# A change to a kernel

A Trainium2 kernel in raw Bass. Each change is traced through the code before it is run; then its result is given, and at the end why.

## The inputs

From the reference program:

~~~python
D_MODEL = 1024
BATCH = 1
SEQ = 512
DEPTH = 2
GRID_W = 64
EPS = 1e-6
Q_BLOCK = 128
ROPE_THETA = 10000.0
NEG_INF = -1e30
N_GROUPS = 4
GROUP_WIDTH = D_MODEL // N_GROUPS
MIX_WIDTH = N_GROUPS * GROUP_WIDTH
D_FF = 256 * ((8 * D_MODEL // 3 + 255) // 256)
NA_HEAD_DIM = 64
NA_HEADS = GROUP_WIDTH // NA_HEAD_DIM
NA_KH = 8
NA_KW = 16
MLA_HEADS = 4
MLA_V = GROUP_WIDTH // MLA_HEADS
MLA_NOPE = 64
MLA_ROPE = 32
MLA_Q_RANK = D_MODEL // 4
MLA_KV_RANK = D_MODEL // 8
DIFF_HEADS = 4
DIFF_V = GROUP_WIDTH // DIFF_HEADS
DIFF_QK = DIFF_V // 2
GQA_HEADS = 4
GQA_KV_HEADS = 2
GQA_DIM = GROUP_WIDTH // GQA_HEADS
T5_BUCKETS = 32
T5_MAX_DIST = 128
A_IN = 3 * NA_HEADS * NA_HEAD_DIM
B_IN = MLA_Q_RANK + MLA_KV_RANK + MLA_ROPE
C_IN = 3 * DIFF_HEADS * DIFF_V
D_IN = (GQA_HEADS + 2 * GQA_KV_HEADS) * GQA_DIM
IN_WIDTH = A_IN + B_IN + C_IN + D_IN
IN_SPLITS = [A_IN, A_IN + B_IN, A_IN + B_IN + C_IN]
DEPTH_2 = 1
D_MIX = D_MODEL
D_GROUP = D_MIX // 4
HEAD_DIM = 64
def setup_inputs(seed=0):
    out = dict(first_inputs(seed))
    for name, value in second_inputs(seed + 1).items():
        if name != "x":
            out[name + "_2"] = value
    return out
def setup_inputs(seed=0):
    import zlib
    import numpy as np
    out = dict(_drawn_inputs(seed))
    spreads = {}
    factors = {'na_q_norm': 2.801,
     'na_k_norm': 3.006,
     'mla_q_lat_norm': 3.06,
     'mla_q_norm': 3.273,
     'mla_k_norm': 2.911,
     'diff_q_norm': 3.804,
     'diff_k_norm': 3.815,
     'gqa_q_norm': 3.039,
     'b_forget_2': 46.28,
     'rwkv_w2_2': 8.0,
     'rwkv_a0_2': 4.501,
     'rwkv_a2_2': 4.441,
     'rwkv_ln_g_2': 5.867,
     'rwkv_ln_b_2': 8.0,
     'lru_conv_b_2': 4.053,
     'lru_b_a_2': 64.0,
     'lru_b_x_2': 50.524}
    for name, (base, spread) in spreads.items():
        noise = np.random.default_rng([zlib.crc32(name.encode()), seed]).standard_normal(out[name].shape)
        drawn = base * np.exp(spread * noise) if base else spread * noise
        out[name] = jnp.asarray(drawn.astype(out[name].dtype))
    for name, factor in factors.items():
        out[name] = (out[name] * factor).astype(out[name].dtype)
    return out
~~~

## The kernel

This version passes the check below. Parts that the changes do not touch are left out, as marked.

~~~python
from contextlib import ExitStack
import numpy as np
import concourse.bass as bass
from concourse import mybir
F32 = mybir.dt.float32
F32R = mybir.dt.float32r
ALU = mybir.AluOpType
ACT = mybir.ActivationFunctionType
AX = mybir.AxisListType
P = 128
D = 1024
S = 512
DEPTH = 2
# ... lines 14 to 20 left out
T = S // P
HEADS = 4
# ... lines 23 to 81 left out
MIXERS = ["na", "diff", "gqa", "mla"]
MIX_AT = {"na": 0, "mla": 1, "diff": 2, "gqa": 3}
MIX_END = {m: max(u for u, x in enumerate(UNITS) if x[0] == m) for m in MIXERS}
# ... lines 85 to 99 left out
TURNS = ([("na", t, None) for t in range(T)] + [("lat", t, EVERY * t) for t in range(T)] +
         [("diff", t, EVERY * (T + t)) for t in range(T)] + [("gqa", t, GQ_TURN + EVERY * t) for t in range(T)] +
         [("up", m, UP + EVERY * m) for m in range(2 * T)] + [("mla", m, ML_TURN + EVERY * m) for m in range(2 * T)] +
         [("y " + m, j, MIX_END[m] + GN_TURN) for m in MIXERS for j in range(2)])
TURNS.sort(key=lambda x: -1 if x[2] is None else x[2])
# ... lines 105 to 111 left out
assert all(len({TURNS[n][0] for n in x}) == 1 for at, x in TURNS_BY_STEP.items() if at is not None)
def nth(step, first, every, n):
    k, rest = divmod(step - first, every)
    return k if rest == 0 and 0 <= k < n else None
# ... lines 116 to 156 left out
N_CHUNK = S // CHUNK
# ... lines 158 to 162 left out
                  ("ln_g", G), ("ln_b", G), ("lora_w", G), ("w_a", P), ("w_x", P)):
    SMALL[_name] = sum(n for _, n in SMALL.values()), _n
N_SMALL_CONST = SMALL["ln_g"][0]
# ... lines 166 to 172 stand in the diff
          "key_root": 14, "decay_logs": 14, "decay_exps": 15, "key": 15, "beta": 16, "features": 17}
assert BESIDE["features"] < N_FOX + 2
def at_layer(l, per_layer, n):
    return l * per_layer + n
def build_program(nc, A, out):
    ctx = ExitStack()
    with ctx:
        place = [(nc.sbuf_base + 63) // 64 * 64]
        def sb(name, shape, dtype=F32, at=None):
            size = 4 * int(np.prod(shape[1:]))
            if at is None:
# ... lines 184 to 186 left out
        def sem(name):
            return ctx.enter_context(nc.semaphore(name))
# ... lines 189 to 244 left out
        bank = [ctx.enter_context(nc.psum_tensor(f"bank{b}", [P, S], F32)) for b in range(8)]
        SCORE, TURNED, MIXED, MISC = 0, 2, 4, 6
# ... lines 247 to 253 left out
        OPERAND_2 = DEPTH * 3 * KD
# ... lines 255 to 284 left out
        y_split = sem("y_split")
# ... lines 286 to 348 left out
        rw_r, rw_k, rw_v, rw_lora = rw_mix[:, 0:2], rw_mix[:, 2:4], rw_mix[:, 4:6], rw_mix[:, 6, :]
        rw_ld, rw_cum, rw_a, rw_kk = (tiles(work, 14 + 2 * j, 2) for j in range(4))
        rw_inv, rw_prev, rw_dec = (tiles(work, 2 * j, 2) for j in range(3))
        rw_alpha, rw_beta, rw_kappa = (tiles(t5_flat, 2 * j, 2) for j in range(3))
        rw_norm = rw_kappa
        rw_rho, rw_bonus, rw_key = rw_r, rw_cum, rw_ld
        states = wide[:, FQ_T * S:FQ_T * S + 3 * P].rearrange("p (z n) -> p z n", z=3)
        tail = t5_flat[:, 6 * S:6 * S + 2 * N_CHUNK].rearrange("p (j g) -> p j g", j=2)
        bonus = t5_flat[:, 6 * S + 2 * N_CHUNK:6 * S + 2 * N_CHUNK + T * HEADS].rearrange("p (t h) -> p t h", t=T)
        v_tok, alpha_tok, beta_tok = (tokens(work, 2 * j) for j in range(3))
        kappa_tok, y_tok, y_sq = (tokens(work, 14 + 2 * j) for j in range(3))
# ... lines 360 to 383 left out
        fox_taken = sem("fox_taken")
# ... lines 385 to 387 left out
        turn2_copied = sem("turn2_copied")
# ... lines 389 to 412 left out
        kk_least = sem("kk_least")
        kk_root = sem("kk_root")
        decay_logs = sem("decay_logs")
# ... lines 416 to 421 stand in the diff
        level_u = [sem(f"level_u{par}") for par in range(2)]
        level_u_ready = [sem(f"level_u_ready{par}") for par in range(2)]
        level_done = [sem(f"level_done{par}") for par in range(2)]
# ... lines 425 to 460 left out
        def _(sp):
# ... lines 462 to 500 left out
            with sp.Fori(0, DEPTH) as l:
# ... lines 502 to 511 left out
            def load_columns2(n, w, pieces):
                load_columns(DEPTH, n, w, pieces)
            for n, pieces in enumerate(IN2_PANELS):
                if n == 2:
                    sp.wait_ge(x_ready, 4 * DEPTH + 1)
# ... lines 517 to 532 left out
        def _(pool):
# ... lines 534 to 543 left out
            with pool.Fori(0, DEPTH) as l:
# ... lines 545 to 556 left out
            add_squares(4 * DEPTH)
        @block.tensor
        def _(pe):
# ... lines 560 to 567 left out
            def root_sums(n, spread_too=True):
                pe.wait_ge(ones_ready, 1)
                pe.wait_ge(sq_added, (n + 1) * (KD - 1))
                for t in range(T):
                    last = pe.matmul(bank[MISC][:, t:t + 1], sq_sum[:, t * P:(t + 1) * P], ones[:, 0:1], start=True, stop=True)
                last.then_inc(ssq_ready, 1)
                pe.wait_ge(diag_ready, n + 1)
                if spread_too:
                    for t in range(T):
                        cut = slice(t * P, (t + 1) * P)
                        last = pe.matmul(bank[MISC + 1][:, cut], ones[:, :], diag[:, cut], start=True, stop=True)
                    last.then_inc(spread_done, 1)
                else:
                    pe.nop().then_inc(spread_done, 1)
            def product(to, left, right, n, ready=None, hid=None):
                for k in range(n):
                    if ready is not None:
                        pe.wait_ge(h_ready, ready + k + 1)
                    if hid is not None and k in (0, n - 1):
# ... lines 587 to 591 left out
            def h_parts(cut=slice(None)):
                return [lambda k, x=x: x[:, k, cut] for x in (h_hi, h_lo)]
            def w_parts(i, k, n, cut, a=0):
                return [lambda k_, x=x: x[:, k_, cut] for x in parts(i, k, n, a)]
            def split(l, i, more=0):
                pe.wait_ge(split_ready[i % 2], used(l, i, more) + 2)
            def gate_up(l, i, b, g, more=0, ready=None):
                split(l, i, more)
                pe.wait_ge(pair_free, g + 1)
                for j in range(2):
                    last = product(bank[2 * b + j][:, :], w_parts(i, KD, P, slice(None), j * D), h_parts(), KD,
                                   ready if j == 0 else None)
                last.then_inc(gate_up_done, 1)
            def down(l, i, b, d, hid_count, more=0):
                split(l, i, more)
                pe.wait_ge(down_added, d + 1)
                product(bank[MIXED + b][:, :], w_parts(i, KH, P, slice(None)),
# ... lines 609 to 627 left out
            def project(l):
                for n, (a, w) in enumerate(IN_CHUNKS):
# ... lines 630 to 634 left out
                    for t in range(T):
# ... lines 636 to 638 left out
                        product(bank[m % 4][:, 0:w], h_parts(slice(t * P, (t + 1) * P)), w_parts(i, KD, w, slice(None)), KD,
# ... lines 640 to 642 left out
            def turn(l, n):
                kind, t, _ = TURNS[n]
                if n >= 2:
                    freed, count = turns_freed(n - 2)
                    pe.wait_ge({"turn": turn_copied, "up": up_copied, "y": y_split}[freed],
                               at_layer(l, {"turn": N_TP, "up": 2 * T, "y": 2 * len(MIXERS)}[freed], count))
                b = bank[MISC + n % 2]
# ... lines 650 to 661 left out
                else:
                    mixer = MIXERS.index(kind[2:])
                    pe.wait_ge(gn_scaled, at_layer(l, len(MIXERS), mixer + 1))
# ... lines 665 to 679 left out
            def operands(mixer, h, i):
                cut = slice(i * P, (i + 1) * P)
# ... lines 682 to 689 left out
                return qk_T[b:b + n, q, cut], qk_T[b:b + n, k, :]
# ... lines 691 to 694 left out
            def attention(l):
                pe.wait_ge(proj_copied, at_layer(l, N_PROJ, N_PROJ))
                for step in range(N_U + GN_COPY):
# ... lines 698 to 719 left out
                    if step - 3 in OUTPUTS:
# ... lines 721 to 725 left out
                        for t in range(T):
                            last = pe.matmul(bank[MIXED + v % 2][:, 0:HD], probsT[:, v % 2, t * P:(t + 1) * P],
# ... lines 728 to 731 left out
            def project_out(l, first, split_all, done, added, count):
                pe.wait_ge(y_split, split_all)
                for c in range(D // PW):
                    split(l, first + c)
                    for j in range(PW // P):
# ... lines 737 to 739 left out
                        product(bank[d % 4][:, :], w_parts(first + c, KD, PW, slice(j * P, (j + 1) * P)), h_parts(), KD)\
                            .then_inc(done, 1)
            with pe.Fori(0, DEPTH) as l:
# ... lines 743 to 745 left out
                project_out(l, PAN_OUT, at_layer(l, 2 * len(MIXERS), 2 * len(MIXERS)), out_done, out_added,
# ... lines 747 to 749 left out
            def project2():
                for m, (n, kind, at, t) in enumerate(IN2_STEPS):
                    if t == 0:
                        split(DEPTH, n)
# ... lines 754 to 759 left out
                    if kind == "tok":
                        last = product(bank[m % 4][:, 0:G], h_parts(slice(t * P, (t + 1) * P)),
                                       w_parts(n, KD, G, slice(None)), KD, ready)
                    else:
                        last = product(bank[m % 4][:, :], w_parts(n, KD, P if kind == "lora" else G,
                                                                  slice(t * P, (t + 1) * P)), h_parts(), KD, ready)
                    last.then_inc(in2_done, 1)
                    if m == 3:
# ... lines 768 to 777 stand in the diff
            def lru_gate_products(ct):
                if ct:
                    pe.wait_ge(lru_acts, 1)
                else:
                    pe.wait_ge(lru_conv, 1)
                for g, name in enumerate(("w_a", "w_x")):
                    for par in range(2):
                        rows_ = slice(par * HD, (par + 1) * HD)
                        last = pe.matmul(bank[MISC + g][rows_, :], small(name)[rows_, ct * HD:(ct + 1) * HD],
                                         lru_xc[rows_, ct, :], start=True, stop=True)
                last.then_inc(lru_gates, 1)
            def rwkv_rates(ct):
# ... lines 790 to 794 left out
                cut = slice(ct * P, (ct + 1) * P)
                for g in range(2):
                    rows_ = slice(g * RW_LORA, (g + 1) * RW_LORA)
                    last = pe.matmul(bank[MISC + g][:, :], small("lora_w")[rows_, cut], rw_lora[rows_, :],
                                     start=True, stop=True)
                last.then_inc(lora_up, 1)
            def rwkv_key_sums():
                pe.wait_ge(kk_sq, 1)
                pe.wait_ge(rates_ready, 2)
                for ct in range(2):
                    last = pe.matmul(bank[MISC + ct][:, :], small("head_ones"), rw_norm[:, ct, :], start=True, stop=True)
# ... lines 806 to 814 left out
            def fox():
# ... lines 816 to 818 left out
                for step in range(N_FOX + 2):
                    u = step
                    if u < N_FOX:
# ... lines 822 to 825 left out
                        b, cut = h % 2 * HD, slice(i * P, (i + 1) * P)
                        s = bank[SCORE + u % 2][:, 0:n]
                        pe.matmul(s, feat2[b:b + HD, FQ_T + h // 2, cut], feat2[b:b + HD, FK_T + h // 2, 0:n],
                                  start=True, stop=False)
                        pe.wait_ge(cum_ready, h + 1)
                        pe.matmul(s, cum_sel[:, h, cut], ones_wide[0:HEADS, 0:n], start=False, stop=False)
# ... lines 832 to 834 left out
                    if 0 <= u < N_FOX:
# ... lines 836 to 843 left out
                    if 0 <= u < N_FOX:
                        h, i = FOX_UNITS[u]
                        pe.wait_ge(fox_T, u + 1)
                        if u >= 2:
                            pe.wait_ge(fox_taken, u - 1)
                        for t in range(i + 1):
                            last = pe.matmul(bank[MIXED + u % 2][:, 0:HD], probsT[:, u % 2, t * P:(t + 1) * P],
                                             tok2[:, t, TOK_V + h * HD:TOK_V + (h + 1) * HD], start=(t == 0), stop=(t == i))
                        last.then_inc(fox_mix, 1)
                    beside_fox(step)
            def stick():
                pe.wait_ge(fox_taken, N_FOX)
                for step in range(N_FOX + 3):
                    u = step
                    if u < N_FOX:
                        h, i = FOX_UNITS[u]
                        n = (i + 1) * P
                        if u >= 2:
# ... lines 862 to 866 left out
                    if 0 <= u < N_FOX:
# ... lines 868 to 874 left out
                    u = step - 3
                    if 0 <= u < N_FOX:
                        h, i = FOX_UNITS[u]
                        pe.wait_ge(sb_T, u + 1)
                        if u >= 2:
                            pe.wait_ge(sb_taken, u - 1)
                        for t in range(i + 1):
                            last = pe.matmul(bank[MIXED + u % 2][:, 0:HD], probsT[:, u % 2, t * P:(t + 1) * P],
# ... lines 883 to 904 stand in the diff
                    cut = slice(c * P, (c + 1) * P)
                    if c:
                        pe.wait_ge(y_ready, c)
                    for par in range(2):
                        rows_ = slice(par * HD, (par + 1) * HD)
                        for b, right in ((par, rw_alpha), (2 + par, rw_rho)):
                            for j, left in enumerate((rw_beta, rw_kappa)):
                                for pair in range(2):
                                    o = (2 * j + pair) * P
# ... lines 914 to 919 stand in the diff
                            o = slice(q * P, (q + 1) * P)
                            last = pe.transpose(bank[LEVEL_U[par]][:, o], level_T[:, o], ident[:, :])
                        last.then_inc(level_u[par], 1)
# ... lines 923 to 927 left out
                    for v in range(1, LEVELS):
                        for par in range(2):
                            pe.wait_ge(inverse_ready[par], c * LEVELS + v)
                            for q in (2 * par, 2 * par + 1):
                                o = slice(q * P, (q + 1) * P)
                                last = pe.matmul(bank[LEVEL_U[par]][:, o], level_T[:, o], inverse[:, o], start=True, stop=True)
                            last.then_inc(level_u[par], 1)
                        for par in range(2):
                            pe.wait_ge(level_u_ready[par], c * (LEVELS - 1) + v)
                            for q in (2 * par, 2 * par + 1):
                                o = slice(q * P, (q + 1) * P)
# ... lines 939 to 955 left out
                    for half in range(2):
                        g = 2 * c + half
                        rows_ = slice(half * HD, (half + 1) * HD)
                        pe.wait_ge(wu_ready, c + 1)
                        pe.wait_ge(state_ready, g + 1)
                        for q in range(HEADS):
                            h, pair, par = head_of(q)
                            feat = slice(par * HD, (par + 1) * HD)
# ... lines 964 to 968 left out
                        for q in range(HEADS):
                            h, pair, par = head_of(q)
                            o = bank[0][par * HD:(par + 1) * HD, pair * HD:(pair + 1) * HD]
                            head = slice(h * HD, (h + 1) * HD)
# ... lines 973 to 975 left out
                    for q in range(HEADS):
                        h, pair, par = head_of(q)
                        head = slice(h * HD, (h + 1) * HD)
                        feat = slice(par * HD, (par + 1) * HD)
                        o = bank[2 + par][:, pair * HD:(pair + 1) * HD]
                        pe.matmul(o, pairs_r[:, par, (2 + pair) * P:(3 + pair) * P], v_tok[:, c, head], start=True, stop=False)
                        for half in range(2):
                            rows_ = slice(half * HD, (half + 1) * HD)
# ... lines 984 to 987 left out
                                      start=False, stop=False, skip_group_check=True)
                        last = pe.matmul(o, pairs_r[:, par, pair * P:(pair + 1) * P], sa_tok[:, q * HD:(q + 1) * HD],
                                         start=False, stop=True)
# ... lines 991 to 1004 stand in the diff
            pe.wait_ge(x_ready, 4 * DEPTH + 3)
            for t in range(T):
# ... lines 1007 to 1015 left out
        def _(act):
# ... lines 1017 to 1019 left out
            def norm_in(n, first=None, later=None):
                if first is None:
                    act.wait_ge(x_ready, n + 1)
                for k in range(KD):
                    if first is not None:
# ... lines 1025 to 1029 left out
                    if k == KD - 1 and later is not None:
# ... lines 1031 to 1051 left out
            def ffn(l, f):
                c = 0 if f == 1 else 2
                n_norm = at_layer(l, 4, c)
                for half in range(2):
# ... lines 1056 to 1058 left out
                    def tile(j, i, next_):
                        at = bass.ds(i * (2 * S) + j * S, S) if i is not None else slice(j * S, (j + 1) * S)
                        turn_ = 0 if i is None else i * 2
                        more = 0 if i is None else i
# ... lines 1063 to 1101 left out
            def out_splits(l, first, done, count, after):
                for c in range(D // PW + 2):
# ... lines 1104 to 1107 left out
                    elif after is not None and c == D // PW:
# ... lines 1109 to 1121 left out
            def turn_copy(l, n):
                kind, t, _ = TURNS[n]
                act.wait_ge(turned, at_layer(l, N_TURNED, n + 1))
                whole = bank[MISC + n % 2]
# ... lines 1126 to 1130 left out
                cut = slice(t * P, (t + 1) * P)
                if kind == "lat":
                    for j in range(2):
                        act.activation(lat_T[:, j, cut], b[:, j, :], ACT.Copy, scale=col("mla_q_lat_norm", j))
                    last = act.activation(lat_T[:, 2, cut], b[:, 2, :], ACT.Copy, scale=col("mla_kv_lat_norm"))
                elif kind == "gqa":
                    last = act.copy(qk_T[:, GQ_T:GQ_T + 3, cut], b[:, 0:3, :])
# ... lines 1138 to 1140 left out
                else:
                    o = NA_T if kind == "na" else DF_T
                    act.activation(qk_T[:, o:o + 2, cut], b[:, 0:2, :], ACT.Copy, scale=col(kind + "_q_norm"))
                    last = act.activation(qk_T[:, o + 2:o + 4, cut], b[:, 2:4, :], ACT.Copy, scale=col(kind + "_k_norm"))
                last.then_inc(turn_copied, 1)
            def attention(l):
                act.wait_ge(lam_dots, at_layer(l, 1, 1))
                act.activation(lam[:, 0:2], lam[:, 0:2], ACT.Exp).then_inc(lam_exps, 1)
                for step in range(N_U + GN_COPY + 1):
                    for n, mixer in enumerate(MIXERS):
                        if step == MIX_END[mixer] + GN_COPY:
                            for j in range(2):
                                m = turn_at("y " + mixer, j)
                                act.wait_ge(turned, at_layer(l, N_TURNED, m + 1))
                                act.activation(h_hi[:, 2 * MIX_AT[mixer] + j, :], bank[MISC + m % 2][:, :], ACT.Copy,
# ... lines 1156 to 1174 left out
                    if step == UP_END:
                        act.nop().then_inc(hi_ready[PAN_LAT % 2], 1)
# ... lines 1177 to 1179 left out
                    for n, mixer in enumerate(MIXERS):
                        if step == MIX_END[mixer] + GN_ROOT:
                            act.wait_ge(gn_mean, at_layer(l, len(MIXERS), n + 1))
# ... lines 1183 to 1185 left out
            with act.Fori(0, DEPTH) as l:
# ... lines 1187 to 1208 left out
            def project2():
                norm_root(4 * DEPTH)
                act.drain()
                for m, (n, kind, at, t) in enumerate(IN2_STEPS):
# ... lines 1213 to 1225 left out
                    if (m + 1 == N_IN2 or IN2_STEPS[m + 1][0] != n) and n + 2 < len(IN2_PANELS):
                        split(DEPTH, n + 2, in2_width(n + 2))
# ... lines 1228 to 1236 left out
            def lru_sigmoids(ct):
                act.wait_ge(lru_gates, ct + 1)
                act.activation(lru_r[:, ct, :], bank[MISC][:, :], ACT.Sigmoid, bias=col2("lru_b_a_2", ct))
                act.activation(lru_i[:, ct, :], bank[MISC + 1][:, :], ACT.Sigmoid, bias=col2("lru_b_x_2", ct))\
# ... lines 1241 to 1260 left out
            def rwkv_sigmoids(ct):
                act.wait_ge(lora_up, ct + 1)
                act.activation(rw_ld[:, ct, :], bank[MISC][:, :], ACT.Sigmoid, bias=col2("rwkv_w0_2", ct))
                act.activation(rw_a[:, ct, :], bank[MISC + 1][:, :], ACT.Sigmoid, bias=col2("rwkv_a0_2", ct))\
# ... lines 1265 to 1284 left out
            def fox():
                for step in range(N_FOX + 1):
                    u = step
                    if u < N_FOX:
# ... lines 1289 to 1302 left out
            def stick():
                for step in range(N_FOX + 2):
                    u = step
                    if u < N_FOX:
# ... lines 1307 to 1317 left out
                    if 0 <= u < N_FOX:
# ... lines 1319 to 1324 left out
                    if u >= 0:
                        n = (FOX_UNITS[u][1] + 1) * P
                        act.wait_ge(sb_turned, u + 1)
# ... lines 1328 to 1344 stand in the diff
                    act.wait_ge(fromv_done, c + 1)
                    act.copy(from_v, bank[7][:, 0:G]).then_inc(fromv_ready, 1)
                    for v in range(1, LEVELS):
                        for par in range(2):
                            o = slice(par * 2 * P, (par + 1) * 2 * P)
                            act.wait_ge(level_u[par], c * LEVELS + v + 1)
                            act.copy(level_U[:, o], bank[LEVEL_U[par]][:, o]).then_inc(level_u_ready[par], 1)
                    act.wait_ge(wu_done, c + 1)
                    act.copy(w_T, bank[4][:, 0:G])
                    act.copy(u_tok, bank[5][:, 0:G]).then_inc(wu_ready, 1)
                act.wait_ge(yn_mean, 1)
                inverse_root(gn_rs[:, :, :], gn_ms[:, :, :]).then_inc(yn_root, 1)
            norm_in(4 * DEPTH, OPERAND_2)
# ... lines 1358 to 1370 stand in the diff
        @block.vector
        def _(dve):
            dve.memset(ones[:, :], 1.0).then_inc(ones_ready, 1)
            dve.nop().then_inc(pair_free, 2)
            dve.nop().then_inc(down_added, 2)
            for s in range(2):
                dve.nop().then_inc(split_ready[s], 1)
# ... lines 1378 to 1382 left out
            dve.nop().then_inc(x_ready, 1)
# ... lines 1384 to 1396 left out
            def norm_in(first, gain=None, later=None):
                gained(first, 0, gain)
                for k in range(KD):
# ... lines 1400 to 1402 left out
                    if k == KD - 1 and later is not None:
# ... lines 1404 to 1411 left out
            def norm_root(n, spread_too=True):
                dve.wait_ge(ssq_ready, n + 1)
                dve.tensor_scalar(mean_sq[:, :], bank[MISC][:, 0:T], 1.0 / D, EPS, ALU.mult, ALU.add).then_inc(mean_ready, 1)
# ... lines 1415 to 1418 left out
                if spread_too:
                    dve.wait_ge(spread_done, n + 1)
                    dve.tensor_copy(rstd, bank[MISC + 1][:, :])
# ... lines 1422 to 1465 left out
            def ffn(l, f):
                c = 0 if f == 1 else 2
                n_norm = at_layer(l, 4, c)
                for half in range(2):
# ... lines 1470 to 1472 left out
                    def tile(j, i, next_):
                        at = bass.ds(i * (2 * S) + j * S, S) if i is not None else slice(j * S, (j + 1) * S)
                        turn_ = 0 if i is None else i * 2
                        more = 0 if i is None else i
# ... lines 1477 to 1484 left out
                    def add(c, i):
                        turn_ = KD - 2 if i is None else i * 2
                        dve.wait_ge(down_done, d + turn_ + c + 1)
                        x = x_flat[:, bass.ds(i * (2 * S) + c * S, S)] if i is not None else xT[:, KD - 2 + c, :]
                        dve.scalar_tensor_tensor(x, bank[MIXED + c][:, :], 0.5, x, ALU.mult, ALU.add).then_inc(down_added, 1)
# ... lines 1490 to 1500 left out
                dve.nop().then_inc(x_ready, 1)
# ... lines 1502 to 1602 left out
            def mla_scale(l, t, j):
# ... lines 1604 to 1613 left out
                dve.nop().then_inc(prepared, 1)
            def prepare(l, step):
                t = nth(step, GQ_SUM, EVERY, T)
                if t is not None:
# ... lines 1618 to 1620 left out
                t = nth(step, GQ_SCALE, EVERY, T)
                if t is not None:
                    seg_scale(l, "gqa", t)
                t = nth(step, ML_SUM, 2 * EVERY, T)
                if t is not None:
                    mla_squares(l, t)
                t = nth(step, ML_SUM + 1, 2 * EVERY, T)
                if t is not None:
                    mla_sums(t)
                m = nth(step, ML_SCALE, EVERY, 2 * T)
                if m is not None:
                    mla_scale(l, *divmod(m, 2))
                if step == UP_END + 1:
                    dve.wait_ge(hi_ready[PAN_LAT % 2], used(l, PAN_LAT) + 1)
                    dve.nop().then_inc(split_ready[PAN_LAT % 2], 1)
# ... lines 1636 to 1654 left out
            def attention(l):
                dve.wait_ge(bias_ready, at_layer(l, 1, 1))
                for step in range(N_U + GN_COPY + 1):
                    for n, mixer in enumerate(MIXERS):
                        if step == MIX_END[mixer] + GN_COPY:
                            for j in range(2):
                                dve.wait_ge(y_hi_ready, at_layer(l, 2 * len(MIXERS), 2 * n + j + 1))
                                k = 2 * MIX_AT[mixer] + j
                                dve.scalar_tensor_tensor(h_lo[:, k, :], bank[MISC + turn_at("y " + mixer, j) % 2][:, :],
                                                         mix_gain(mixer, j), h_hi[:, k, :].bitcast(F32),
                                                         ALU.mult, ALU.subtract).then_inc(y_split, 1)
# ... lines 1666 to 1686 left out
                    if step - 3 in OUTPUTS:
# ... lines 1688 to 1695 left out
                        dve.tensor_scalar(mixed[:, MIXERS.index(mixer) % 2, i, h * HD:(h + 1) * HD],
                                          bank[MIXED + v % 2][:, 0:HD], share[:, at:at + 1], None, ALU.mult)\
                            .then_inc(mix_taken, 1)
                    prepare(l, step)
                    for n, mixer in enumerate(MIXERS):
# ... lines 1701 to 1716 left out
                        if step == MIX_END[mixer] + GN_SCALE:
                            dve.wait_ge(gn_root, at_layer(l, len(MIXERS), n + 1))
# ... lines 1719 to 1725 left out
            def project_out(l, first, done, added, count, after):
                for c in range(2):
                    split(l, first + c, PAN)
                for c in range(D // PW):
# ... lines 1730 to 1735 left out
                    elif after is not None and c + 2 == D // PW:
                        split(l, after, PAN)
                dve.drain()
                dve.nop().then_inc(x_ready, 1)
# ... lines 1740 to 1743 left out
            with dve.Fori(0, DEPTH) as l:
# ... lines 1745 to 1761 left out
            def project2():
                for m, (n, kind, at, t) in enumerate(IN2_STEPS):
# ... lines 1764 to 1782 left out
                    if (m + 1 == N_IN2 or IN2_STEPS[m + 1][0] != n) and n + 2 < len(IN2_PANELS):
                        split(DEPTH, n + 2, KD * sum(w for _, w in IN2_PANELS[n + 2]))
            def mixed_parts(m, k):
                for j in range(2):
                    dve.wait_ge(y_hi_ready, at_layer(DEPTH, 2 * len(MIXERS), m + j + 1))
                    dve.tensor_tensor(h_lo[:, k + j, :], bank[MISC + j][:, :], h_hi[:, k + j, :].bitcast(F32), ALU.subtract)\
                        .then_inc(y_split, 1)
# ... lines 1790 to 1797 left out
            def lru_conv_of(ct):
# ... lines 1799 to 1805 left out
                if ct:
                    dve.drain()
                    dve.nop().then_inc(lru_conv, 1)
                    dve.tensor_copy(lru_sp[:, 0:2], col2("lru_lambda_2", 0, 2)).then_inc(lru_lam, 1)
            def lru_log_a():
# ... lines 1811 to 1821 left out
                dve.nop().then_inc(lru_la, 1)
# ... lines 1823 to 1846 left out
            def rwkv_shift(j):
# ... lines 1848 to 1853 left out
                if j == 6:
                    dve.drain()
                    dve.nop().then_inc(rw_mixed, 1)
# ... lines 1857 to 1861 left out
            def rwkv_key_least():
                dve.wait_ge(kk_ss, 1)
                for ct in range(2):
                    last = dve.tensor_scalar(rw_norm[:, ct, :], bank[MISC + ct][:, :], 1e-12, None, ALU.max)
                last.then_inc(kk_least, 1)
            def rwkv_decay_logs():
# ... lines 1868 to 1875 left out
                dve.nop().then_inc(decay_logs, 1)
# ... lines 1877 to 1882 left out
            def rwkv_beta():
# ... lines 1884 to 1886 left out
                dve.tensor_tensor(rw_beta, rw_kk, rw_a, ALU.mult)
                dve.drain()
            def rwkv_features():
                dve.wait_ge(decay_exps, 1)
                for ct in range(2):
                    dve.scalar_tensor_tensor(rw_bonus[:, ct, :], rw_r[:, ct, :], col2("rwkv_r_k_2", ct), rw_key[:, ct, :],
                                             ALU.mult, ALU.mult)
                dve.tensor_tensor(rw_alpha, rw_kk, rw_prev, ALU.mult)
                dve.tensor_tensor(rw_beta, rw_beta, rw_inv, ALU.mult)
                dve.tensor_tensor(rw_kappa, rw_key, rw_inv, ALU.mult)
# ... lines 1897 to 1900 left out
                dve.nop().then_inc(rw_feats, 1)
# ... lines 1902 to 1913 left out
            def fox():
                for step in range(N_FOX + 2):
                    u = step
                    if u < N_FOX:
# ... lines 1918 to 1926 left out
                    if u >= 0:
# ... lines 1928 to 1932 left out
                        dve.tensor_scalar(mixed[:, 0, i, h * HD:(h + 1) * HD], bank[MIXED + u % 2][:, 0:HD],
                                          share[:, u % 4:u % 4 + 1], None, ALU.mult).then_inc(fox_taken, 1)
# ... lines 1935 to 1939 left out
            def stick():
                for step in range(N_FOX + 3):
                    u = step
                    if u < N_FOX:
                        i = FOX_UNITS[u][1]
                        n, cut = (i + 1) * P, slice(i * P, (i + 1) * P)
# ... lines 1946 to 1950 left out
                        dve.tensor_tensor(keep[:, cut], keep[:, cut], small("strict_mul"), ALU.mult)
# ... lines 1952 to 1959 left out
                        dve.tensor_tensor(rest[:, cut], rest[:, cut], small("strict_add"), ALU.add).then_inc(sb_logit, 1)
                    u = step - 3
                    if u >= 0:
# ... lines 1963 to 1972 stand in the diff
                        dve.tensor_tensor(to[:, par, :].rearrange("p (z t) -> p z t", z=4),
                                          bank[b][:, :].rearrange("p (z t) -> p z t", z=4), across(small(mask), 4), ALU.mult)
                    def level(v, par):
                        z = slice(par * 2 * P, (par + 1) * 2 * P)
# ... lines 1977 to 1979 left out
                    def less(to, par, one, x):
                        z = slice(par * 2 * P, (par + 1) * 2 * P)
                        view = lambda y: y[:, z].rearrange("p (z t) -> p z t", z=2)
                        dve.tensor_tensor(view(to), across(ident[:, :], 2) if one else view(to), view(x), ALU.subtract)
                    for par in range(2):
                        masked(pairs_a, par, par, "strict_T")
# ... lines 1986 to 1991 stand in the diff
                    for par in range(2):
                        less(inverse_T, par, True, level_T)
                    dve.drain()
                    for v in range(LEVELS):
                        for par in range(2):
# ... lines 1997 to 2001 left out
                            if v == 0:
                                dve.drain()
                                dve.nop().then_inc(inverse_ready[par], 1)
                        for par in range(2 if v else 0):
# ... lines 2006 to 2010 left out
                            dve.nop().then_inc(inverse_ready[par], 1)
                    for half in range(2):
                        g = 2 * c + half
                        rows_ = slice(half * HD, (half + 1) * HD)
                        dve.wait_ge(wu_ready, c + 1)
                        dve.wait_ge(sa_done, g + 1)
                        for par in range(2):
                            o = slice(par * P, (par + 1) * P)
# ... lines 2019 to 2028 left out
                    for par in range(2):
                        y = y_tok[:, c, :].rearrange("p (z a n) -> p a z n", z=2, a=2)[:, par]
# ... lines 2031 to 2033 left out
            def rwkv_out():
                y = y_tok.rearrange("p t (h n) -> p (t h) n", h=HEADS)
# ... lines 2036 to 2050 left out
                dve.tensor_tensor(sq, v, spread(bonus.rearrange("p t h -> p (t h)"), HD), ALU.mult)
# ... lines 2052 to 2054 left out
                dve.tensor_tensor(y_tok, y_tok, across(small("ln_g"), T), ALU.mult)
                dve.drain()
                dve.tensor_tensor(y_tok, y_tok, across(small("ln_b"), T), ALU.add)
                dve.drain()
                dve.tensor_tensor(y_tok, y_tok, y_sq, ALU.add)
            dve.wait_ge(cols2_loaded, 16)
            norm_root(4 * DEPTH)
            project2()
# ... lines 2063 to 2072 stand in the diff
            mixed_parts(4, 4)
            project_out(DEPTH, PAN2_OUT, out2_done, out2_added, 0, None)
            norm_out(4 * DEPTH + 1, "final_g_2", col2)
# ... lines 2076 to 2117 left out
def lay_out(inputs):
# ... lines 2119 to 2122 left out
    def columns(v, n):
        v = np.tile(v, (1, max(1, P * n // v.shape[1])))
        return v.reshape(DEPTH, n, P).transpose(0, 2, 1)
    arrays["cols"] = np.ascontiguousarray(np.concatenate([columns(a[k], n) for k, (_, n) in COLS.items()], 2))
    arrays["first_gain"] = np.ascontiguousarray(np.concatenate([a["ffn1_norm"], a["norm_g_2"]], 0)
                                                .reshape(DEPTH + 1, KD, P).transpose(0, 2, 1))
    init = np.array([[0.8 - 0.6 * np.exp(-0.3 * l)] for l in range(DEPTH)])
    given = {"lambda_init": init.astype(np.float32), "one_less_init": (1.0 - init).astype(np.float32),
             "diff_lambda": a["diff_lambda"].reshape(DEPTH, -1)}
    arrays["rows"] = np.ascontiguousarray(np.concatenate([given.get(k, a.get(k)) for k in ROWS], 1))
    rpb = a["na_rpb"]
    rel = np.zeros((DEPTH, 2, GRID_W, HEADS, NA_M, GRID_W), np.float32)
# ... lines 2135 to 2139 left out
    arrays["na_rel"] = rel.reshape(DEPTH, P, HEADS, NA_M * GRID_W)
# ... lines 2141 to 2163 left out
~~~

## The check

Each version is built for the chip and then run in the instruction-level simulator with its race detector on. The run must end, and the outputs must be finite and agree with the reference within bounds. A version can fail by a data race, a semaphore race, a deadlock, NaN or inf, wrong values, a read of memory that it has not written, or a refusal by the build. The simulator fills memory that was never written with NaN and refuses most reads of bytes that still belong to an earlier tile.

## Change 1, to the kernel above

~~~diff
--- before.py
+++ after.py
@@ -166,7 +166,10 @@
 assert sum(SMALL["w_x"]) <= HEADS * NA_M * GRID_W
 FOX_UNITS = [(h, i) for h in range(HEADS) for i in range(T)]
 N_FOX = len(FOX_UNITS)
-N_TURN2 = 14
+TURN2_FOX, TURN2_RWKV = 0, 2
+TURN2_STICK = TURN2_RWKV + 2 * T
+TURN2_OUT = TURN2_STICK + 2
+BESIDE_STICK = {"fox": 1, "rwkv": 4, "bonus": 4 + 2 * T}
 BESIDE = {"conv": 0, "softplus": 2, "gates": (2, 4), "sigmoids": (3, 5), "shift": 2, "log_a": 6, "exps": 7, "room": 8,
           "root": 9, "scan": 10, "lru_hi": 11, "lru_lo": 12,
           "tanh": 6, "rates": (7, 9), "rate_sigmoids": (8, 10), "key_squares": 11, "key_sums": 12, "key_least": 13,
@@ -416,6 +419,7 @@
         decay_exps = sem("decay_exps")
         rw_feats = sem("rw_feats")
         bonus_done = sem("bonus_done")
+        bonus_taken = sem("bonus_taken")
         tok_copied = sem("tok_copied")
         pairs_done = sem("pairs_done")
         level_ready = [sem(f"level_ready{par}") for par in range(2)]
@@ -768,10 +772,11 @@
                         root_sums(4 * DEPTH)
             def turn_tokens(n, parts):
                 if n >= 2:
-                    if 4 <= n - 2 < 12:
-                        pe.wait_ge(turn2_copied, n - 2 - 4 + 1)
+                    if TURN2_RWKV <= n - 2 < TURN2_STICK:
+                        pe.wait_ge(turn2_copied, n - 2 - TURN2_RWKV + 1)
                     else:
-                        pe.wait_ge(y_split, at_layer(DEPTH, 2 * len(MIXERS), n - 2 + 1))
+                        m = n - 2 if n - 2 < TURN2_RWKV else n - 2 - 2 * T
+                        pe.wait_ge(y_split, at_layer(DEPTH, 2 * len(MIXERS), m + 1))
                 for j, part in enumerate(parts):
                     last = pe.transpose(bank[MISC + n % 2][:, j * P:(j + 1) * P], part, ident[:, :])
                 last.then_inc(turn2, 1)
@@ -883,22 +888,31 @@
                                              tok2[:, t, TOK_SV + h * HD:TOK_SV + (h + 1) * HD], start=(t == 0),
                                              stop=(t == i))
                         last.then_inc(sb_mix, 1)
+                    beside_stick(step)
             def turn_mixed(n, m):
                 pe.wait_ge(gated, n + 1)
                 for j in range(2):
                     turn_tokens(m + j, [mixed[:, n, i, j * P:(j + 1) * P] for i in range(T)])
-            def rwkv_turns(m):
+            def rwkv_turns(t):
                 pe.wait_ge(rw_feats, 1)
-                for t in range(T):
-                    cut = slice(t * P, (t + 1) * P)
-                    turn_tokens(m + 2 * t, [rw_v[:, 0, cut], rw_v[:, 1, cut], rw_alpha[:, 0, cut], rw_alpha[:, 1, cut]])
-                    turn_tokens(m + 2 * t + 1, [rw_beta[:, 0, cut], rw_beta[:, 1, cut], rw_kappa[:, 0, cut],
-                                                rw_kappa[:, 1, cut]])
+                cut, m = slice(t * P, (t + 1) * P), TURN2_RWKV + 2 * t
+                turn_tokens(m, [rw_v[:, 0, cut], rw_v[:, 1, cut], rw_alpha[:, 0, cut], rw_alpha[:, 1, cut]])
+                turn_tokens(m + 1, [rw_beta[:, 0, cut], rw_beta[:, 1, cut], rw_kappa[:, 0, cut], rw_kappa[:, 1, cut]])
+            def rwkv_bonus():
+                pe.wait_ge(turn2_copied, 2 * T)
                 for t in range(T):
                     for ct in range(2):
-                        last = pe.matmul(bank[MIXED][:, t * HEADS:(t + 1) * HEADS], rw_bonus[:, ct, t * P:(t + 1) * P],
+                        last = pe.matmul(bank[MISC][:, t * HEADS:(t + 1) * HEADS], rw_bonus[:, ct, t * P:(t + 1) * P],
                                          small("head_sel")[:, ct * HEADS:(ct + 1) * HEADS], start=(ct == 0), stop=(ct == 1))
                 last.then_inc(bonus_done, 1)
+            def beside_stick(step):
+                if step == BESIDE_STICK["fox"]:
+                    turn_mixed(0, TURN2_FOX)
+                t = nth(step, BESIDE_STICK["rwkv"], 2, T)
+                if t is not None:
+                    rwkv_turns(t)
+                if step == BESIDE_STICK["bonus"]:
+                    rwkv_bonus()
             def rwkv_chunks():
                 pe.wait_ge(tok_copied, 1)
                 for c in range(T):
@@ -914,6 +928,10 @@
                                     last = pe.matmul(bank[b][:, o:o + P], left[rows_, pair, cut], right[rows_, pair, cut],
                                                      start=True, stop=True)
                     last.then_inc(pairs_done, 1)
+                    if c == 0:
+                        pe.wait_ge(bonus_taken, 1)
+                        turn_mixed(1, TURN2_STICK)
+                        pe.wait_ge(y_split, at_layer(DEPTH, 2 * len(MIXERS), 4))
                     for par in range(2):
                         pe.wait_ge(level_ready[par], c + 1)
                         for q in (2 * par, 2 * par + 1):
@@ -991,14 +1009,11 @@
                     last.then_inc(y_done, 1)
             project2()
             fox()
-            turn_mixed(0, 0)
             stick()
-            turn_mixed(1, 2)
-            rwkv_turns(4)
             rwkv_chunks()
             pe.wait_ge(gated, 3)
             for j in range(2):
-                turn_tokens(12 + j, [y_tok[:, i, j * P:(j + 1) * P] for i in range(T)])
+                turn_tokens(TURN2_OUT + j, [y_tok[:, i, j * P:(j + 1) * P] for i in range(T)])
             pe.wait_ge(lru_done, 2)
             project_out(DEPTH, PAN2_OUT, at_layer(DEPTH, 2 * len(MIXERS), 6), out2_done, out2_added, 0)
             root_sums(4 * DEPTH + 1)
@@ -1328,17 +1343,22 @@
                         if u >= 2:
                             act.wait_ge(sb_mix, u - 1)
                         act.copy(probsT[:, u % 2, 0:n], bank[TURNED + u % 2][:, 0:n]).then_inc(sb_T, 1)
+                    beside_stick(step)
             def mixed_copies(m, k):
                 for j in range(2):
                     act.wait_ge(turn2, m + j + 1)
                     act.copy(h_hi[:, k + j, :], bank[MISC + (m + j) % 2][:, :]).then_inc(y_hi_ready, 1)
-            def rwkv():
-                for t in range(T):
+            def beside_stick(step):
+                if step == BESIDE_STICK["fox"]:
+                    mixed_copies(TURN2_FOX, 0)
+                t = nth(step, BESIDE_STICK["rwkv"], 2, T)
+                if t is not None:
                     for j, (x, y) in enumerate(((v_tok, alpha_tok), (beta_tok, kappa_tok))):
-                        m = 4 + 2 * t + j
+                        m = TURN2_RWKV + 2 * t + j
                         act.wait_ge(turn2, m + 1)
                         act.copy(x[:, t, :], bank[MISC + m % 2][:, 0:G])
                         act.copy(y[:, t, :], bank[MISC + m % 2][:, G:2 * G]).then_inc(turn2_copied, 1)
+            def rwkv():
                 act.drain()
                 act.nop().then_inc(tok_copied, 1)
                 for c in range(T):
@@ -1358,13 +1378,12 @@
             act.wait_ge(cols2_loaded, 16)
             project2()
             fox()
-            mixed_copies(0, 0)
             act.preload_act_table_set("natural_log_exp_and_others")
             stick()
-            mixed_copies(2, 2)
+            mixed_copies(TURN2_STICK, 2)
             rwkv()
             act.wait_ge(gated, 3)
-            mixed_copies(12, 4)
+            mixed_copies(TURN2_OUT, 4)
             out_splits(DEPTH, PAN2_OUT, out2_done, 0, None)
             norm_in(4 * DEPTH + 1)
             norm_root(4 * DEPTH + 1)
@@ -1963,10 +1982,14 @@
                         h, i = FOX_UNITS[u]
                         dve.wait_ge(sb_mix, u + 1)
                         dve.tensor_copy(mixed[:, 1, i, h * HD:(h + 1) * HD], bank[MIXED + u % 2][:, 0:HD]).then_inc(sb_taken, 1)
+                    if step == BESIDE_STICK["fox"] + 1:
+                        mixed_parts(0, 0)
+                    if step == BESIDE_STICK["bonus"] + 1:
+                        dve.wait_ge(bonus_done, 1)
+                        dve.tensor_copy(bonus, bank[MISC][:, 0:T * HEADS].rearrange("p (t h) -> p t h", t=T))\
+                            .then_inc(bonus_taken, 1)
             def rwkv_chunks():
                 dve.memset(states[:, 0, :], 0.0).then_inc(state_ready, 1)
-                dve.wait_ge(bonus_done, 1)
-                dve.tensor_copy(bonus, bank[MIXED][:, 0:T * HEADS].rearrange("p (t h) -> p t h", t=T))
                 for c in range(T):
                     dve.wait_ge(pairs_done, c + 1)
                     def masked(to, par, b, mask):
@@ -1986,6 +2009,8 @@
                     dve.drain()
                     for par in range(2):
                         level(0, par).then_inc(level_ready[par], 1)
+                    if c == 0:
+                        mixed_parts(2, 2)
                     for par in range(2):
                         masked(pairs_r, par, 2 + par, "incl_T")
                     dve.drain()
@@ -2063,10 +2088,8 @@
             forget_cum_sums()
             fox()
             gate(mixed[:, 0], TOK_FG)
-            mixed_parts(0, 0)
             stick()
             gate(mixed[:, 1], TOK_SG)
-            mixed_parts(2, 2)
             rwkv_chunks()
             rwkv_out()
             gate(y_tok, TOK_RG)
~~~

### Trace

1. The hunks in order.
- Constants: `N_TURN2` is replaced by `TURN2_FOX` = 0, `TURN2_RWKV` = 2, `TURN2_STICK` = 2 + 8 = 10, `TURN2_OUT` = 12. `BESIDE_STICK` = fox 1, rwkv 4, bonus 12.
- A new semaphore `bonus_taken`.
- `turn_tokens`: the wait for a free bank (`MISC + n % 2`, banks 6 and 7) is renumbered on `turn2_copied` and `y_split`.
- PE: `beside_stick(step)` inside `stick`; `rwkv_turns(t)` handles one t; `rwkv_bonus` writes bank 6 instead of bank 4.
- PE `rwkv_chunks`: at c == 0, a wait on `bonus_taken`, the stick turns, and a wait on `y_split`.
- PE main order: the calls between `fox`, `stick` and `rwkv_chunks` are gone; the last turns use `TURN2_OUT`.
- ACT: `beside_stick` takes the fox copies and the token copies; `rwkv()` now begins at `act.drain()`.
- ACT main order: `stick()`, `mixed_copies(TURN2_STICK, 2)`, `rwkv()`.
- DVE: `mixed_parts(0, 0)` at step 2, the bonus copy at step 13, `mixed_parts(2, 2)` in chunk 0.

2. Do the renumbered bank waits match? `at_layer(DEPTH, 8, k)` is 16 + k. Turns 0 and 1 have no wait. For n = 2 and 3, n-2 is 0 and 1, so `y_split` >= 17 and 18. For n = 4, `turn2_copied` >= 1; for n = 9, >= 6; for n = 10 and 11, >= 7 and 8. For n = 12 and 13, m = 10 - 8 = 2 and 3, so `y_split` >= 19 and 20. Each wait names the reader of the turn two earlier in the same bank, so the counting is right.

3. Do the fox turns in stick make progress? PE step 1 runs `turn_mixed(0, 0)`, which needs `gated` >= 1; DVE does `gate(mixed[:, 0], TOK_FG)` before its `stick()`. ACT at the end of step 1 waits `turn2` >= 1 and 2 and increments `y_hi_ready`. DVE runs `mixed_parts(0, 0)` at the end of step 2, which reads banks 6 and 7 and raises `y_split` to 17 and 18. None of those printed waits needs PE past step 2. The hidden waits of the stick pipeline cannot be read here. Banks 6 and 7 were last read beside fox by `rwkv_key_least`, at fox step 13 on DVE, in front of the gate that PE waited on.

4. Token turns, by step: t = `nth(step, 4, 2, 4)`, so steps 4, 6, 8 and 10 carry t = 0 to 3.
- Step 4: turns 2 and 3, `turn2` reaches 4, and ACT's waits are 3 and 4. `turn2_copied` becomes 2.
- Step 6: turns 4 and 5 need `turn2_copied` >= 1 and 2. Met.
- Step 10: turns 8 and 9 need 5 and 6, both met by step 8's copies; `turn2` ends at 10 and `turn2_copied` at 8.
The total of `turn2` after PE `stick()` is therefore exactly 10.

5. Which memory do the token copies overwrite, now that they run during stick? `v_tok`, `alpha_tok` and `beta_tok` sit on work 0 to 5, the home of `rw_inv`, `rw_prev` and `rw_dec`; `kappa_tok` sits on work 14, the home of `rw_ld`/`rw_key`. PE waits `rw_feats`, and ACT waits the turn, so the printed feature reads are over. Whether stick's `keep`, `rest` or probabilities share work 0 to 5 is in left-out lines and stays open.

6. Bonus: PE at step 12 waits `turn2_copied` >= 8, so both banks have been read by ACT. The matmuls write `bank[MISC]` columns 0 to 15, each group of two started at ct 0 and closed at ct 1 before the next opens, so the clearing of has-written bits by a later `start` does no harm to a closed group. DVE waits `bonus_done` at step 13, copies, and signals `bonus_taken`. DVE may read PSUM and write SBUF, so the operands are legal. `rw_bonus` is work 16, and `y_tok` first writes it in the chunks, which follow this on DVE.

7. Now the hand-over after stick. Which waits went with the removed calls? PE formerly ran `turn_mixed(1, 2)` before `rwkv_chunks()`. It now runs that call inside `rwkv_chunks`, at c == 0, behind these lines in program order:
`pe.wait_ge(tok_copied, 1)` as the function's first statement, then the pairs products and `pairs_done`, then `pe.wait_ge(bonus_taken, 1)` and `turn_mixed(1, TURN2_STICK)`.
So turn 10 cannot be issued until `tok_copied` is 1.

8. Who raises `tok_copied`? ACT does, with `act.nop().then_inc(tok_copied, 1)`, the second statement of the new `rwkv()`. In front of `rwkv()` on the same queue stands `mixed_copies(TURN2_STICK, 2)`. Its first trip, j = 0, is `act.wait_ge(turn2, 10 + 0 + 1)`, that is `turn2` >= 11.

9. Could `turn2` reach 11 some other way? Its printed increment is the end of `turn_tokens`, once per turn. Step 4 leaves it at 10 after turns 0 to 9. Turn 10 is the eleventh, and it lies behind PE's `tok_copied` wait. ACT waits for `turn2` = 11 before it can raise `tok_copied`; PE waits for `tok_copied` = 1 before it can raise `turn2` to 11. Neither moved the signal: `beside_stick` on ACT ends with `turn2_copied` only, and the nop stayed in `rwkv()`. The cycle closes with two engines and two semaphores, whatever the timing.

10. Could DVE break it? DVE after `stick()` gates `mixed[:, 1]`, enters `rwkv_chunks`, sets `states` and waits `pairs_done` >= 1, which PE posts only after `tok_copied`. DVE stops too, and it has no printed increment of either semaphore.

11. Had the hand-over moved, the remaining place would be chunk 0: DVE posts `level_ready` before `mixed_parts(2, 2)`, and PE waits `y_split` >= 20 before using more banks, which matches the later use of `bank[7]` for `from_v`. No second fault appears there.

12. Weighing: the open matter of step 5 concerns a hidden overlap that is merely possible and would be met during stick. The cycle of steps 7 to 9 is on printed lines and certain on every schedule. The forecast is that the run stops after stick, with PE on `tok_copied`, ACT on `turn2` >= 11 and DVE on `pairs_done`.

Verdict before the run: it deadlocks (chance of passing: 2 in 100).

### Result

The version deadlocked.

~~~text
DeadlockException: Deadlock detected!
simulate(): machine quiescent with 44 timeline(s) still parked — deadlock:
  core 0 I-13131: parked on SemWait { wait: SyncWait { sync_type: semaphore, id: 218, ant_name: Some("pairs_done"), wait_mode: sem_ge_imm, wait_value: Some(1), wait_reg: None }, receive_overhead_ns: 7 }
  core 0 I-13688: parked on SemWait { wait: SyncWait { sync_type: semaphore, id: 96, ant_name: Some("barrier_Pool_Activation_PE_DVE_SP_gather"), wait_mode: sem_ge_imm, wait_value: Some(4), wait_reg: None }, receive_overhead_ns: 8 }
  core 0 I-6511: parked on SemWait { wait: SyncWait { sync_type: semaphore, id: 217, ant_name: Some("tok_copied"), wait_mode: sem_ge_imm, wait_value: Some(1), wait_reg: None }, receive_overhead_ns: 29 }
[cut]
~~~

## Trying a fix

Steps 7 to 10 found this: the message has `tok_copied` parked on 1 and `pairs_done` parked on 1, PE's and DVE's waits. ACT's `turn2` wait for 11 is not in the shown, cut part. `tok_copied` must be raised before ACT waits for the stick turns.

~~~diff
--- before.py
+++ after.py
@@ -1362,4 +1362,5 @@
                 act.drain()
                 act.nop().then_inc(tok_copied, 1)
+                mixed_copies(TURN2_STICK, 2)
                 for c in range(T):
                     act.wait_ge(fromv_done, c + 1)
@@ -1381,5 +1382,4 @@
             act.preload_act_table_set("natural_log_exp_and_others")
             stick()
-            mixed_copies(TURN2_STICK, 2)
             rwkv()
             act.wait_ge(gated, 3)
~~~

ACT now posts `tok_copied` behind its drain, then waits for `turn2` 11 and 12. PE can post `pairs_done` and both turns; ACT raises `y_hi_ready` to 20 before its first `fromv_done` wait, DVE brings `y_split` to 20, and PE goes on. No count changes. The risk left is an overlap in left-out lines, of the token tiles with stick's buffers or of the pair tiles with `mixed`; no printed line shows one. Chance of passing: 80 in 100.

The patched version passed the check.

The run confirms that the reordered ACT queue lets stick, the chunks and the outputs finish within bounds; the patched version was not run on a chip. The patch cures the fault: ACT signals `tok_copied` before it waits for a stick turn, and no wait is added. All the moves of the change are kept, none of them tested alone. The overlaps that the forecast left open rested on left-out lines. No other printed place needs mending.

## Why change 1 failed

The rule comes from the code: an engine's queue runs its waits in program order, so a signal that stands behind a wait cannot help to satisfy it. Before the change PE ran `turn_mixed(1, 2)` ahead of `rwkv_chunks()`, so the turns that ACT waited for did not depend on `tok_copied`.

A chip would be harmed too (not run): the Trainium skill's page "Debugging Trainium Hangs" names unsatisfiable semaphore waits as a cause of kernel hangs.

The trace in hindsight. The verdict was right, and steps 7 to 9 decided it. Recounted, `turn2` is 2 after the fox turns and 10 after the four token pairs; the waits of steps 2 and 4 agree.

Step 3's account of banks 6 and 7 rests on the left-out `beside_fox` and gate lines. Step 5 left open whether stick's buffers share the token tiles; the patched version keeps those copies in stick, and the check met no such fault. The bank reuse in step 11 rests partly on left-out lines and also passed. Nothing here was run on a chip.

To carry over. When work is moved past a handshake on one engine, list for each engine the order of its waits and increments around the new place, and check that a signal the moved work now waits behind is not raised by another engine only after it has waited, directly or through further engines, for that same work.
